# A change to a kernel

A Trainium2 kernel in raw Bass. Each change is traced through the code before it is run; then its result is given, and at the end why.

## The inputs

From the reference program:

~~~python
D_MODEL = 1024
BATCH = 1
SEQ = 512
DEPTH = 1
DEC_BATCH = 1
DEC_SEQ = 1024
PAST_LEN = 128
D_MIX = D_MODEL
A_WIDTH = D_MIX // 2
B_WIDTH = D_MIX - A_WIDTH
CHUNK = 128
A_HEADS = 4
A_HEAD_DIM = A_WIDTH // A_HEADS
POOL_WINDOWS = (2, 4, 8, 16)
B_GROUPS = len(POOL_WINDOWS)
B_GROUP_DIM = B_WIDTH // B_GROUPS
N_GROUPS = 4
EXPERTS_PER_GROUP = 8
N_EXPERTS = N_GROUPS * EXPERTS_PER_GROUP
TOP_K = 2
D_EXPERT = D_MODEL // 2
ROW_BLOCK = 128
N_MOD = 6
LN_EPS = 1e-5
ALPHA = (2.0 * DEPTH) ** 0.25
BETA = (8.0 * DEPTH) ** -0.25
kernel_name = "hybrid_sgu_pool_hmoe_encoder"
_drawn_inputs = setup_inputs
def setup_inputs(seed: int = 0) -> dict:
    key = jax.random.key(seed)
    ks = jax.random.split(key, 26)
    L = DEPTH
    def nrm(k, shape, s):
        return jax.random.normal(k, shape, jnp.float32) * s
    return {
        "x_prompt": nrm(ks[0], (BATCH, SEQ, D_MODEL), 1.0),
        "x_sample": nrm(ks[1], (DEC_BATCH, DEC_SEQ, D_MODEL), 1.0),
        "c_prompt": nrm(ks[2], (BATCH, D_MODEL), 1.0),
        "c_sample": nrm(ks[3], (DEC_BATCH, D_MODEL), 1.0),
        "w_ada": nrm(ks[4], (L, D_MODEL, N_MOD * D_MODEL), D_MODEL ** -0.5),
        "b_ada": nrm(ks[5], (L, N_MOD * D_MODEL), 0.02),
        "w_in": nrm(ks[6], (L, D_MODEL, 2 * A_WIDTH + B_WIDTH), D_MODEL ** -0.5),
        "v_norm_g": 1.0 + nrm(ks[7], (L, A_WIDTH), 0.02),
        "v_norm_b": nrm(ks[8], (L, A_WIDTH), 0.02),
        "w_spatial": nrm(ks[9], (L, A_HEADS, CHUNK, CHUNK), CHUNK ** -0.5),
        "b_spatial": 1.0 + nrm(ks[10], (L, A_HEADS, CHUNK), 0.1),
        "w_pool": nrm(ks[11], (L, B_GROUPS, B_GROUP_DIM, B_GROUP_DIM), B_GROUP_DIM ** -0.5),
        "pool_scale": 1.0 + nrm(ks[12], (L, B_WIDTH), 0.1),
        "w_out": nrm(ks[13], (L, D_MIX, D_MODEL), BETA * D_MIX ** -0.5),
        "ln1_g": 1.0 + nrm(ks[14], (L, D_MODEL), 0.02),
        "ln1_b": nrm(ks[15], (L, D_MODEL), 0.02),
        "w_route_group": nrm(ks[16], (L, D_MODEL, N_GROUPS), D_MODEL ** -0.5),
        "b_route_group": nrm(ks[17], (L, N_GROUPS), 0.01),
        "w_route_expert": nrm(ks[18], (L, D_MODEL, N_EXPERTS), D_MODEL ** -0.5),
        "b_route_expert": nrm(ks[19], (L, N_GROUPS, EXPERTS_PER_GROUP), 0.01),
        "w_gate_up": nrm(ks[20], (L, N_EXPERTS, D_MODEL, 2 * D_EXPERT), D_MODEL ** -0.5),
        "w_down": nrm(ks[21], (L, N_EXPERTS, D_EXPERT, D_MODEL), BETA * D_EXPERT ** -0.5),
        "ln2_g": 1.0 + nrm(ks[22], (L, D_MODEL), 0.02),
        "ln2_b": nrm(ks[23], (L, D_MODEL), 0.02),
    }
def setup_inputs(seed=0):
    import zlib
    import numpy as np
    out = dict(_drawn_inputs(seed))
    spreads = {}
    factors = {'v_norm_g': 5.944,
     'v_norm_b': 8.0,
     'b_route_group': 20.694,
     'b_route_expert': 13.566,
     'ln2_g': 7.961,
     'ln2_b': 8.214,
     'b_spatial': 3.036,
     'pool_scale': 2.76}
    for name, (base, spread) in spreads.items():
        noise = np.random.default_rng([zlib.crc32(name.encode()), seed]).standard_normal(out[name].shape)
        drawn = base * np.exp(spread * noise) if base else spread * noise
        out[name] = __import__('jax').numpy.asarray(drawn.astype(out[name].dtype))
    for name, factor in factors.items():
        out[name] = (out[name] * factor).astype(out[name].dtype)
    return out
~~~

## The kernel

This version passes the check below. Parts that the changes do not touch are left out, as marked.

~~~python
from contextlib import ExitStack
import concourse.bass as bass
from concourse import mybir
F32 = mybir.dt.float32
F32R = mybir.dt.float32r
I32 = mybir.dt.int32
ACT = mybir.ActivationFunctionType
ALU = mybir.AluOpType
AX = mybir.AxisListType
P = 128
D = 1024
KD = D // P
SEQS = (512, 1024)
T = sum(SEQS)
NT = T // P
# ... lines 16 to 19 left out
NG = 4
EPG = 8
NE = NG * EPG
# ... lines 23 to 78 left out
def encoder(nc, ins, outs):
    ctx = ExitStack()
    with ctx:
# ... lines 82 to 90 left out
            def take(self, name, shape, dt=F32):
                n = 4
                for s in shape[1:]:
                    n *= s
                t = nc.alloc_sbuf_tensor_at(name, list(shape), dt, offset=self.at)
                self.at += (n + 31) // 32 * 32
                assert self.at <= top, (name, self.at - top)
                return t
# ... lines 99 to 133 left out
        router_w = r.take("router_w", [P, KD, NG + NE])
        router_b = r.take("router_b", [P, NG + NE])
# ... lines 136 to 138 left out
        logits = r.take("logits", [P, NT, NG + NE])
# ... lines 140 to 145 left out
        ident = r.take("ident", [P, P])
# ... lines 147 to 161 left out
        PB0 = r.at
        pbuf = r.take("pbuf", [P, len(WINDOWS), PW])
        AB0 = r.at
        assert PB0 == C0 + 1312 + 40 * KB
        abuf = r.take("abuf", [P, len(WINDOWS), PW])
        SP0 = r.at
        w_spT = r.take("w_spT", [P, HEADS, P])
        s_off = r.take("s_off", [P, HEADS, P])
        mod_rows = [Region(r.at - 2 * KB + KB * s).take(f"mod_rows{s}", [P, ADA_N // 4]) for s in range(2)]
        w_pool = r.take("w_pool", [P, len(WINDOWS), P])
        c_in = r.take("c_in", [2 * KD, P])
        c_act = r.take("c_act", [2 * KD, P])
        col_rows = r.take("col_rows", [NCOL, P])
        cols = r.take("cols", [P, NCOL])
        mod = r.take("mod", [P, 2, CB])
        gain1 = r.take("gain1", [P, 2, KD])
        v_stat = r.take("v_stat", [P, 6])
        v_mv = r.take("v_mv", [P, 2])
        v_rstd = r.take("v_rstd", [P, 1])
        edge_i = r.take("edge_i", [P, EDGE])
        edge_w = r.take("edge_w", [P, 2, len(WINDOWS), EDGE])
# ... lines 183 to 188 stand in the diff
        z2_h = [r.take(f"z2_h{s}", [P, KD, P], F32R) for s in range(2)]
        z2_l = [r.take(f"z2_l{s}", [P, KD, P], F32R) for s in range(2)]
        g1b = r.take("g1b", [P, D])
        sc2b = r.take("sc2b", [P, D])
        sh2b = Region(PB0).take("sh2b", [P, D])
        ln_g = r.take("ln_g", [P, D])
        ln_b = r.take("ln_b", [P, D])
        w_mid = Region(W0).take("w_mid", [P, KD, 3, AW])
        w_col = Region(W0 + 48 * KB).take("w_col", [P, KD, 3, AW])
        def halves(t):
            return t[:].rearrange("p (a n) -> p a n", a=2)
        g1b, sc2b, sh2b = [[halves(b), w_col[:, 2 * j + 2:2 * j + 4, 1, :]] for j, b in enumerate((g1b, sc2b, sh2b))]
        ln_g2, ln_b2 = halves(ln_g), halves(ln_b)
        gain_tmp, squares1 = w_mid[:, 4:6, 1, :], w_mid[:, 6:8, 1, :]
        xr = Region(XS0).take("xr", [P, D])
        res = [w_col[:, 0:2, 1, :], halves(Region(V0).take("res", [P, D]))]
        h2 = Region(AB0).take("h2", [P, D])
        g2_rows = Region(AB0).take("g2_rows", [2, D])
        h2T = Region(SP0).take("h2T", [P, KD, P])
        r = Region(Z0 + 8 * KB)
        tri = r.take("tri", [P, P])
# ... lines 210 to 217 left out
        both = r.take("both", [P, 2, NE])
        earlier = r.take("earlier", [P, 2, NE])
# ... lines 220 to 222 left out
        g_b = r.take("g_b", [P, 2, NG])
# ... lines 224 to 265 left out
        g_a = r.take("g_a", [P, NT, NG])
# ... lines 267 to 316 left out
        ps = [ctx.enter_context(nc.psum_tensor(f"bank{b}", [P, 512], F32)) for b in range(8)]
        mod_d = nc.dram_tensor("mod_rows", (2, NMOD * D), F32).ap()
        h2_d = nc.dram_tensor("h2_rows", (1 + T, D), F32).ap()
        x1_d = nc.dram_tensor("x1_rows", (T, D), F32).ap()
        y_d = nc.dram_tensor("y_rows", (PAIRS, D), F32).ap()
        x_in = (ins["x_prompt"][0], ins["x_sample"][0])
        y_out = (outs[0][0], outs[1][0])
        def x_rows(q, t):
            return x_in[q][bass.ds((t - SEQ_TILES[q][0]) * P, P), :]
        def bcast(row, n):
            return row.to_broadcast([P, n])
        w_ada = ins["w_ada"][0].rearrange("(k p) n -> p k n", p=P)
        w_in = ins["w_in"][0].rearrange("(k p) n -> p k n", p=P)
        w_out = ins["w_out"][0].rearrange("(k p) n -> p k n", p=P)
        w_gu = ins["w_gate_up"][0].rearrange("e (k p) n -> e p k n", p=P)
        w_dn = ins["w_down"][0].rearrange("e (k p) n -> e p k n", p=P)
        S = {n: sem(n) for n in (
            "c_loaded rows_loaded small_loaded sp_rows_loaded wsp_loaded ident_made c_silu cT_made c_ready mod_init"
            " colsT_made cols_ready wspT_made wspT_ready rowsum_made rowsum_ready off_made off_ready"
            " edge_iota spl_ones"
            " x_loaded xT_made x0_ready x0_used ada_first ada_made mod_row mod_cols mod_made"
            " k_mod k_high k_low win_h_made win_l_made h_ready hT_h_made hT_l_made"
            " late_made late_row rows_added0 rows_added1 g2_loaded g2_made g2_row g2_added"
            " u_made u_gelu v_made v_gelu v_stats v_rs v_normed p_made p_copied p_kept s_made a_ready"
# ... lines 341 to 347 stand in the diff
            " y_idx y_scattered"
            " last_loaded y_half y_summed f_gated f_taken f_stats f_rstd_made f_gained f_ready f_diag f_summed f_copied f_stored"
            " dve_steps pool_steps dve_carrier pool_carrier sp_carrier"
        ).split()}
        ada_loaded = [sem(f"ada_loaded{s}") for s in range(ADA0_SLOTS)]
        win_loaded = [sem(f"win_loaded{s}") for s in range(WIN_SLOTS)]
        wout_loaded = [sem(f"wout_loaded{j}") for j in range(KD // 2)]
        gu_loaded = [sem(f"gu_loaded{c}") for c in range(4)]
        y_loaded = [sem(f"y_loaded{s}") for s in range(F_SLOTS)]
        x1_loaded = [sem(f"x1_loaded{g}") for g in range(2)]
        dn_loaded = [sem(f"dn_loaded{c}") for c in range(2)]
        def gu_slot(buf, e, c):
            n = (4 * e + c) % GU_SLOTS
            return buf[:, n, :, :] if isinstance(n, int) else buf[:, bass.ds(n, 1), :, :].rearrange("p a k n -> p (a k) n")
        def dn_slot(buf, e, c):
            n = (2 * e + c) % DN_SLOTS
            return buf[:, n, :, :] if isinstance(n, int) else buf[:, bass.ds(n, 1), :, :].rearrange("p a k n -> p (a k) n")
        def z_cols(pair, s):
            return z2T[:, Z_AT[pair], :, s * P:(s + 1) * P]
        def late_slot(n):
            return n % 2 if n < N_LATE - 1 else 0
        def late_by(i, where):
# ... lines 370 to 374 left out
        def _(sp):
# ... lines 376 to 435 left out
            for dst, src in ((router_w[:, :, 0:NG], ins["w_route_group"][0].rearrange("(k p) n -> p k n", p=P)),
                             (router_w[:, :, NG:NG + NE], ins["w_route_expert"][0].rearrange("(k p) n -> p k n", p=P)),
                             (router_b[:, 0:NG], bcast(ins["b_route_group"], NG)),
                             (router_b[:, NG:NG + NE], bcast(ins["b_route_expert"].rearrange("a g e -> a (g e)"), NE))):
# ... lines 440 to 526 left out
            def refill(i, first=False):
# ... lines 528 to 532 left out
                if first:
# ... lines 534 to 541 left out
                if not first:
# ... lines 543 to 548 left out
            refill(0, first=True)
# ... lines 550 to 557 left out
                load_x1(t)
            sp.wait_ge(S["gu_used"], 4 * n_blocks)
            sp.wait_ge(S["g2_added"], 16)
            for dst, src in ((g2b[0], mod_d[0:1, 5 * D:6 * D]), (g2b[1], mod_d[1:2, 5 * D:6 * D]),
                             (ln2_g, ins["ln2_g"]), (ln2_b, ins["ln2_b"])):
                sp.dma_start(dst[:], bcast(src, D)).then_inc(S["last_loaded"], 16)
            sp.wait_ge(S["y_scattered"], n_blocks * 16)
            for t in range(NT):
                s = t % F_SLOTS
                if t >= F_SLOTS:
                    sp.wait_ge(S["y_summed"], 2 * (t - F_SLOTS + 1))
                for part in ((slice(0, 512), slice(512, D)) if t == 0 else (slice(0, D),)):
                    sp.dma_start(y0[s][:, part], y_d[bass.ds(t * P, P), part]).then_inc(y_loaded[s] if part.start == 0 else S["y_half"], 16)
                    sp.dma_start(y1[s][:, part], y_d[bass.ds(T + t * P, P), part]).then_inc(y_loaded[s] if part.start == 0 else S["y_half"], 16)
                if 3 <= t < 6:
                    load_x1(2 * t)
                    load_x1(2 * t + 1)
        @block.gpsimd
        def _(pool):
            st = Steps(pool, S["pool_steps"], S["pool_carrier"])
            st.done(pool.memset(ident[:], 0.0))
            st.sync()
# ... lines 580 to 585 stand in the diff
            pool.memset(sp_l[:], 1.0).then_inc(S["spl_ones"], 1)
            def power(t):
                pool.wait_ge(S["v_stats"], t + 1)
                nc.gpsimd.tensor_tensor(v_rstd[:], v_mv[:, 1:2], half_neg[:], ALU.pow).then_inc(S["v_rs"], 1)
            def add_rows(i, where):
                if (i, where) in POINTS:
                    n = POINTS.index((i, where))
                    c = 2 * D + n * ADA_N
                    pool.wait_ge(S["late_row"], n + 1)
                    if n >= 2:
                        pool.wait_ge(S[f"rows_added{n % 2}"], 64 * (n // 2))
                    rows, w = (open_rows if n < N_OPEN else late_rows)[n % 2], ADA_N // 4
                    for j in range(4):
                        nc.gpsimd.dma_start(mod_d[:, c + j * w:c + (j + 1) * w], rows[32 * j:32 * j + 2, :], accum_op=ALU.add).then_inc(S[f"rows_added{n % 2}"], 16)
            def routing_consts():
                pool.wait_ge(S["z2_l_made"], 2)
                pool.memset(ones[:], 1.0).then_inc(S["rt_consts"], 1)
                pool.memset(earlier[:, 0, :], 0.0).then_inc(S["rt_consts"], 1)
                st.done(pool.memset(tri[:], 1.0))
                st.sync()
                nc.gpsimd.affine_select(out=tri[:], in_=tri[:], compare_op=ALU.is_gt, fill=0.0, base=0,
                                        pattern=[[1, P]], channel_multiplier=-1).then_inc(S["rt_consts"], 1)
# ... lines 608 to 634 left out
            def gather(i, first=False):
                if not first:
                    pool.wait_ge(S["gathered"], 16 * i)
                    pool.wait_ge(S["xgT_made"], i)
                nc.gpsimd.tensor_copy(g_idx[:], table_g[:, bass.ds(0 if first else column(i), 1)]).then_inc(S["idx_ready"], 1)
# ... lines 640 to 659 left out
            gather(0, first=True)
# ... lines 661 to 684 left out
        def _(act):
# ... lines 686 to 689 left out
            nc.scalar.activation(c_cols[:], c_ps, ACT.Copy).then_inc(S["c_ready"], 1)
            def copy_x0(b):
                first = 1 if b % 2 == 0 else 0
                nc.scalar.activation(h_raw[0][:, 4 * (b % 2) + first:4 * (b % 2) + 4, b // 2 * P:(b // 2 + 1) * P],
                                     ps[b][:, first * P:].rearrange("p (k m) -> p k m", k=4 - first), ACT.Copy).then_inc(S["x0_ready"], 1)
            def high_h(t):
                half = slice(t % 2 * P, (t % 2 + 1) * P)
                act.wait_ge(S["h_ready"], t - 1)
                nc.scalar.activation(hT_h[t // 2 % 2][:, :, half], h_raw[t // 2 % 2][:, :, half], ACT.Copy).then_inc(S["hT_h_made"], 1)
            def mod_row_out(k):
# ... lines 700 to 702 left out
                nc.scalar.activation(mod_rows[k % 2][0:98, :], ps[6 + k % 2][0:98, 0:ADA_N // 4], ACT.Copy).then_inc(S["mod_row"], 1)
            def high_win(k):
                act.wait_ge(win_loaded[k % WIN_SLOTS], 16 * (k // WIN_SLOTS + 1))
                for part in ((slice(0, AW), slice(AW, 3 * AW)) if k == 0 else (slice(0, 3 * AW),)):
                    nc.scalar.activation(win_h[:, k, part], win_raw[k % WIN_SLOTS][:, part], ACT.Copy).then_inc(S["win_h_made"], 1)
            def k_high(k):
                act.wait_ge(S["k_mod"], k + 1)
                nc.scalar.activation(hT_h[0][:, k, :], h_raw[0][:, k, :], ACT.Copy).then_inc(S["k_high"], 1)
            def open_row(n):
                act.wait_ge(S["ada_made"], KD + n + 1)
                nc.scalar.activation(open_rows[n][0:98, :], ps[6 + n][0:98, 0:ADA_N // 4], ACT.Copy).then_inc(S["late_row"], 1)
            mod_row_out(0)
            act.wait_ge(S["colsT_made"], 1)
            nc.scalar.activation(cols[:], ps[7][:, 0:NCOL], ACT.Copy).then_inc(S["cols_ready"], 1)
# ... lines 717 to 735 left out
            def row_out(i, where):
                if (i, where) in POINTS:
# ... lines 738 to 741 left out
                    nc.scalar.activation(late_rows[n % 2][0:98, :], ps[POINT_BANK[where]][0:98, 0:ADA_N // 4], ACT.Copy).then_inc(S["late_row"], 1)
# ... lines 743 to 750 left out
            def copy_p(i, b):
                act.wait_ge(S["p_made"], 2 * i + b + 1)
                act.wait_ge(S["p_kept"], i)
                nc.scalar.activation(pbuf[:, 2 * b:2 * b + 2, HALO:HALO + PT], ps[2 + b][:].rearrange("p (k m) -> p k m", k=2), ACT.Copy).then_inc(S["p_copied"], 1)
            def high_z(t, s, pair):
                if not (isinstance(t, int) and t < 2):
                    act.wait_ge(S["mix_made"], t - 1)
                nc.scalar.activation(z2_h[s][:], z_cols(pair, s), ACT.Copy).then_inc(S["z2_h_made"], 1)
            def high_wout(b):
                for j in range(KD // 2):
                    act.wait_ge(wout_loaded[j], 16 * (b + 1))
                    nc.scalar.activation(wout_h[:, 2 * j:2 * j + 2, 2 * b, :], wout_raw[:, 2 * j:2 * j + 2, 2 * b, :], ACT.Copy).then_inc(S["wout_h_made"], 1)
# ... lines 763 to 772 left out
            nc.scalar.activation(w_spT[:], ps[4][:].rearrange("p (h q) -> p h q", h=HEADS), ACT.Copy).then_inc(S["wspT_ready"], 1)
            act.wait_ge(S["rowsum_made"], 1)
            nc.scalar.activation(sp_r[0:1, :], ps[5][0:1, :], ACT.Copy, scale=-2.0).then_inc(S["rowsum_ready"], 1)
            for i in range(1, NP):
# ... lines 777 to 781 left out
                if i == 1:
                    act.wait_ge(S["off_made"], 1)
                    nc.scalar.activation(s_off[:], ps[4][:].rearrange("p (h q) -> p h q", h=HEADS), ACT.Copy).then_inc(S["off_ready"], 1)
# ... lines 785 to 791 left out
                    high_z(1, 1, 0)
                copy_p(i, 0)
                row_out(i, "p1")
                if i < NP - 1:
                    high_h(2 * i + 2)
                else:
                    high_wout(0)
                copy_p(i, 1)
                row_out(i, "p3")
                if i < NP - 1:
                    high_h(2 * i + 3)
                gelu_v(2 * i)
                if i == NP - 1:
                    high_wout(1)
                gelu_v(2 * i + 1)
            def square(t):
                act.wait_ge(S["shift_ready"], t + 1)
                nc.scalar.activation(squares1, res[t % 2], ACT.Square, bias=mv[:, 0:1], accum_out=stat[:, 1:2]).then_inc(S["res_normed"], 1)
            def copy_h2T(t):
                act.wait_ge(S["h2T_made"], t + 1)
                if t >= 1:
                    act.wait_ge(S["logit_made"], t)
# ... lines 814 to 819 stand in the diff
                    act.wait_ge(S["b_copied"], NP)
                    act.wait_ge(S["fb_copied"], 2)
                if t == 2:
                    copy_h2T(0)
                if t < NT - 2:
                    high_z(t + 2, t % 2, t // 2 + 1)
# ... lines 826 to 831 stand in the diff
            def high_dn(e, c):
                act.wait_ge(dn_loaded[c], 16 * (e + 1))
                nc.scalar.activation(dn_slot(dn_h, e, c), dn_slot(dn_raw, e, c), ACT.Copy).then_inc(S["dn_split_h"], 1)
            def silu(i):
                act.wait_ge(S["gu_used"], 4 * i + 4)
                if not (isinstance(i, int) and i == 0):
                    act.wait_ge(S["act_ready"], i)
                nc.scalar.activation(act_s[:], ps[0][:], ACT.Silu).then_inc(S["silu_made"], 1)
            def high_aT(i):
                act.wait_ge(S["aT_e_made"], i + 1)
                nc.scalar.activation(aT_h[:], ps[4][:].rearrange("p (k m) -> p k m", k=KE), ACT.Copy).then_inc(S["aT_h_made"], 1)
            def high_xT(i):
                act.wait_ge(S["xgT_made"], i + 1)
                for b in range(2):
                    last = nc.scalar.activation(xT_h[:, 4 * b:4 * b + 4, :], ps[2 + b][:].rearrange("p (k m) -> p k m", k=4), ACT.Copy)
                last.then_inc(S["xT_h_made"], 1)
            act.sem_inc(S["y_ready"], 1)
            def take_y(i):
                act.wait_ge(S["dn_used"], 2 * i + 2)
                act.wait_ge(S["y_scattered"], 16 * i + 16)
                for b in range(2):
                    last = nc.scalar.activation(y_sb[:, 512 * b:512 * (b + 1)], ps[5 + b][:], ACT.Copy)
# ... lines 854 to 867 left out
            for b in range(2):
                nc.scalar.activation(g2_rows[:, b * AW:(b + 1) * AW], ps[b][0:2, :], ACT.Copy).then_inc(S["g2_row"], 1)
# ... lines 870 to 876 left out
            def expert_block(i, first=False):
# ... lines 878 to 881 left out
                if first:
# ... lines 883 to 887 left out
                if first:
# ... lines 889 to 896 left out
            expert_block(0, first=True)
# ... lines 898 to 901 left out
            for t in range(NT):
                for c in range(2):
                    last = nc.scalar.activation(diag[:, c, t, :], ident[:], ACT.Copy, scale=wts[:, c, t:t + 1])
# ... lines 905 to 907 left out
            for b in range(2):
                nc.scalar.activation(last_h[:, 512 * b:512 * (b + 1)], ps[5 + b][:], ACT.Copy, scale=last_w[:, 0:1]).then_inc(S["w_act"], 1)
# ... lines 910 to 912 left out
            def f_copy(t):
                i = PE_TILES.index(t)
                for b in range(2):
                    act.wait_ge(S["f_summed"], 2 * i + b + 1)
                    nc.scalar.activation(fin[t][:, 512 * b:512 * (b + 1)], ps[2 * (t % F_BANKS) + b][:], ACT.Copy).then_inc(S["f_copied"], 1)
                act.wait_ge(S["f_copied"], 2 * i + 2)
                f_store(t)
            for t in range(NT):
                act.wait_ge(S["f_taken"], t + 1)
                nc.scalar.activation(f_mean[:, t:t + 1], f_sum[:, t:t + 1], ACT.Copy, scale=-1.0 / D).then_inc(S["f_stats"], 1)
                act.wait_ge(S["f_stats"], 2 * t + 1)
                nc.scalar.activation(squares[:], fin[t][:], ACT.Square, bias=f_mean[:, t:t + 1], accum_out=f_sqsum[:, t:t + 1]).then_inc(S["f_stats"], 1)
                if t >= 3 and t - 3 not in PE_TILES:
                    act.wait_ge(S["f_ready"], t - 2)
                    f_store(t - 3)
                if t - 1 in PE_TILES:
                    act.wait_ge(S["f_rstd_made"], t)
                    nc.scalar.activation(diag_r[:, PE_TILES.index(t - 1), :], ident[:], ACT.Copy, scale=f_rstd[:, t - 1:t]).then_inc(S["f_diag"], 1)
                if t - 2 in PE_TILES:
                    f_copy(t - 2)
            act.wait_ge(S["f_ready"], NT - 1 - len(PE_TILES))
            f_store(NT - 2)
            for b in range(2):
                act.wait_ge(S["f_ready"], NT - len(PE_TILES) + b)
                f_store(NT - 1, 512 * b, 512 * (b + 1))
            act.wait_ge(S["f_stored"], 16 * (NT + 1))
        @block.vector
        def _(dve):
            st = Steps(dve, S["dve_steps"], S["dve_carrier"])
            nv = nc.vector
# ... lines 943 to 948 stand in the diff
                st.done(nv.tensor_scalar(edge_w[:, 1, g, :], edge_i[:], -1.0, float(EDGE + w // 2), ALU.mult, ALU.add))
            st.sync()
            for g, w in enumerate(WINDOWS):
                st.done(nv.tensor_scalar(edge_w[:, 1, g, :], edge_w[:, 1, g, :], float(w), None, ALU.min))
            st.sync()
            st.done(nv.reciprocal(edge_w[:], edge_w[:]))
            st.sync()
            def high_gain(lo):
                st.done(nv.tensor_scalar(gain1[:, :, lo:lo + 1], mod[:, :, KD + lo:KD + lo + 1], 1.0, None, ALU.add))
                st.sync()
            def low_win(k):
                dve.wait_ge(S["win_h_made"], k + 2)
                part = slice(AW if k == 0 else 0, 3 * AW)
                nv.tensor_tensor(win_l[:, k, part], win_raw[k % WIN_SLOTS][:, part], win_h[:, k, part].bitcast(F32), ALU.subtract).then_inc(S["win_l_made"], 1)
            def low_win_u():
                dve.wait_ge(S["win_h_made"], 1)
                nv.tensor_tensor(win_l[:, 0, 0:AW], win_raw[0][:, 0:AW], win_h[:, 0, 0:AW].bitcast(F32), ALU.subtract).then_inc(S["x0_used"], 1)
            def modulate_k(pair, k, src):
                return nv.tensor_scalar(h_raw[pair][:, k, :], src, gain1[:, 0, k:k + 1], mod[:, 0, k:k + 1], ALU.mult, ALU.add)
            def mods(k):
                dve.wait_ge(S["mod_cols"], k + 1)
# ... lines 970 to 1043 left out
            def pool_p(i):
# ... lines 1045 to 1054 left out
                for e, here, first in ((0, i in FIRST_PAIRS, 0), (1, i in LAST_PAIRS, PT - EDGE)):
                    if here:
                        for g, w in enumerate(WINDOWS):
                            c = slice(first + HALO - w // 2, first + HALO - w // 2 + EDGE)
                            st.done(nv.tensor_tensor(abuf[:, g, c], abuf[:, g, c], edge_w[:, e, g, :], ALU.mult))
                        st.sync()
                        for g, w in enumerate(WINDOWS):
                            c = slice(first + HALO - w // 2, first + HALO - w // 2 + EDGE)
                            st.done(nv.tensor_tensor(abuf[:, g, c], abuf[:, g, c], pbuf[:, g, first + HALO:first + HALO + EDGE], ALU.subtract))
# ... lines 1064 to 1134 left out
                    dve.wait_ge(S["x1_stored"], 16 * (t - 1))
                for b in range(2):
                    st.done(nv.tensor_tensor(res[t % 2][:, b, :], ps[2 * (t % 2) + b][:], g1b[q][:, b, :], ALU.mult))
                st.sync()
                dve.wait_ge(S["xr_loaded"], 16 * (t + 1))
                nv.scalar_tensor_tensor(res[t % 2], halves(xr), ALPHA, res[t % 2], ALU.mult, ALU.add, accum_out=stat[:, 0:1]).then_inc(S["res_ready"], 1)
                dve.wait_ge(S["res_ready"], t + 1)
                nv.tensor_scalar(mv[:, 0:1], stat[:, 0:1], -1.0 / D, None, ALU.mult).then_inc(S["shift_ready"], 1)
            def h2_out(t, q):
                dve.wait_ge(S["res_normed"], t + 1)
                nv.tensor_scalar(mv[:, 1:2], stat[:, 1:2], 1.0 / D, EPS, ALU.mult, ALU.add).then_inc(S["var_ready"], 1)
                dve.wait_ge(S["shift_ready"], t + 1)
                if t >= 1:
                    dve.wait_ge(S["h2_stored"], 16 * t)
                    dve.wait_ge(S["h2T_made"], t)
                st.done(nv.scalar_tensor_tensor(halves(h2), res[t % 2], mv[:, 0:1], sc2b[q], ALU.add, ALU.mult))
                dve.wait_ge(S["rstd_ready"], t + 1)
                st.sync()
                nv.scalar_tensor_tensor(halves(h2), halves(h2), rstd[:, 0:1], sh2b[q], ALU.mult, ALU.add).then_inc(S["h2_ready"], 1)
            def x1_out(t):
                st.done(nv.scalar_tensor_tensor(res[t % 2], res[t % 2], mv[:, 0:1], ln_g2, ALU.add, ALU.mult))
                st.sync()
# ... lines 1157 to 1163 stand in the diff
                st.sync()
                step(nv.tensor_reduce(em[:], tmp, AX.X, ALU.max))
                step(nv.tensor_tensor(dst, tmp, em[:, :, None].to_broadcast([P, 2, n]), how))
            def select(j):
                a, b = 2 * j, 2 * j + 2
                G, E = logits[:, a:b, 0:NG], logits[:, a:b, NG:NG + NE]
                dve.wait_ge(S["logit_read"], b)
                if j >= 1:
                    dve.wait_ge(S["ranked"], j)
                    st.done(nv.tensor_tensor(earlier[:, 0, :], earlier[:, 1, :], both[:, 1, :], ALU.add))
                step(nv.tensor_reduce(gm[:], G, AX.X, ALU.max))
                first_max(g_b[:], g_b[:], gm, G, NG, ALU.not_equal)
                step(nv.scalar_tensor_tensor(e2[:].rearrange("p t (g e) -> p t g e", g=NG), g_b[:, :, :, None].to_broadcast([P, 2, NG, EPG]), -FAR,
                                             E.rearrange("p t (g e) -> p t g e", g=NG), ALU.mult, ALU.add))
                step(nv.tensor_reduce(v12[:, 0, a:b], e2[:], AX.X, ALU.max))
                first_max(oh[:, 0], e_t[:], v12[:, 0, a:b], e2[:], NE)
                step(nv.scalar_tensor_tensor(e2[:], oh[:, 0], -2 * FAR, e2[:], ALU.mult, ALU.add))
                step(nv.tensor_reduce(v12[:, 1, a:b], e2[:], AX.X, ALU.max))
                first_max(oh[:, 1], e_t[:], v12[:, 1, a:b], e2[:], NE)
                nv.tensor_tensor(both[:], oh[:, 0], oh[:, 1], ALU.add).then_inc(S["sel_ready"], 1)
                dve.wait_ge(S["sel_ready"], 2 * j + 1)
                nv.tensor_tensor(earlier[:, 1, :], earlier[:, 0, :], both[:, 0, :], ALU.add).then_inc(S["sel_ready"], 1)
# ... lines 1186 to 1259 left out
            step(nv.tensor_reduce(gmax[:], logits[:, :, 0:NG], AX.X, ALU.max))
            st.done(nv.tensor_tensor(g_a[:], logits[:, :, 0:NG], gmax[:, :, None].to_broadcast([P, NT, NG]), ALU.subtract))
# ... lines 1262 to 1309 left out
            def expert_block(i, first=False, second=False):
# ... lines 1311 to 1322 left out
                if first:
# ... lines 1324 to 1330 left out
            expert_block(0, first=True)
# ... lines 1332 to 1388 left out
        def _(pe):
            mm = nc.tensor.matmul
            def warm(bank, n):
                for _ in range(n):
                    mm(ps[bank][:, 0:P], ident[:], ident[:], start=True, stop=True)
            def three(out, lh, ll, rh, rl, start, stop):
                mm(out, lh, rh, start=start, stop=False)
                mm(out, lh, rl, start=False, stop=False)
                return mm(out, ll, rh, start=False, stop=stop)
            def transposes(t, banks, x):
                for k in range(KD):
                    last = nc.tensor.transpose(ps[banks + k // 4][:, (k % 4) * P:(k % 4 + 1) * P], x[:, k * P:(k + 1) * P], ident[:])
                last.then_inc(S["xT_made"], 1)
            def chunk(bank, j, part, k, s, start, stop):
                out, c = ps[bank + j // 2][:, j % 2 * PT:(j % 2 + 1) * PT], slice(part * AW + j * P, part * AW + (j + 1) * P)
                mm(out, win_h[:, k, c], hT_h[s][:, k, :], start=start, stop=False)
                mm(out, win_h[:, k, c], hT_l[s][:, k, :], start=False, stop=False)
                return mm(out, win_l[:, k, c], hT_h[s][:, k, :], start=False, stop=stop)
# ... lines 1407 to 1409 left out
            def ada0_mm(k):
# ... lines 1411 to 1420 left out
                for kk in range(KD):
                    for j in range(4):
                        last = mm(ps[6 + k % 2][32 * j:32 * j + 2, 0:w], c_cols[:, kk, :], ada0_raw[slot][:, kk, j * w:(j + 1) * w],
                                  start=kk == 0, stop=kk == KD - 1)
                last.then_inc(S["ada_made"], 1)
            def mod_columns(k):
                pe.wait_ge(S["mod_row"], k + 1)
                for a in range(2):
                    pick_rows = ident[0:98, :].rearrange("p (c a m) -> p a c m", c=2, a=2)[:, a, :, 0:2]
                    last = mm(ps[6 + k % 2][64 * a:64 * (a + 1), 0:4], mod_rows[k % 2][0:98, :], pick_rows, start=True, stop=True)
                last.then_inc(S["mod_cols"], 1)
            def next_pair(k, bank):
                if k == 0:
                    pe.wait_ge(S["x_loaded"], 64)
                for a, x in enumerate((xs, xs_b)):
                    last = nc.tensor.transpose(ps[bank][:, PT + a * P:PT + (a + 1) * P], x[:, k * P:(k + 1) * P], ident[:])
                if k >= KD - 2:
                    last.then_inc(S["xT_made"], 1)
            def late_mm(i, where):
                if (i, where) in POINTS:
# ... lines 1441 to 1443 left out
                    for kk in range(KD):
                        for j in range(4):
                            last = mm(ps[POINT_BANK[where]][32 * j:32 * j + 2, 0:w], c_cols[:, kk, :], ada_raw[slot][:, kk, j * w:(j + 1) * w],
                                      start=kk == 0, stop=kk == KD - 1)
                    last.then_inc(S["late_made"], 1)
            def spatial(i):
                pe.wait_ge(S["v_normed"], 2 * i + 2)
                for h in range(HEADS):
                    for a in range(2):
                        c = h % 2 * PT + a * P
                        last = mm(ps[4 + h // 2][:, c:c + P], v_sb[:, a, h * P:(h + 1) * P], w_spT[:, h, :], start=True, stop=True)
                last.then_inc(S["s_made"], 1)
            def spatial_weights(j):
                if j == 0:
                    pe.wait_ge(S["wsp_loaded"], 16)
                    pe.wait_ge(S["v_gelu"], 2)
                    for h in range(HEADS):
                        last = nc.tensor.transpose(ps[4][:, h * P:(h + 1) * P], w_spT[:, h, :], ident[:])
                    last.then_inc(S["wspT_made"], 1)
                elif j == 1:
                    pe.wait_ge(S["wspT_ready"], 1)
                    mm(ps[5][0:1, :], half_neg[:], w_spT[:].rearrange("p h q -> p (h q)"), start=True, stop=True).then_inc(S["rowsum_made"], 1)
                elif j == 2:
                    pe.wait_ge(S["rowsum_ready"], 1)
                    pe.wait_ge(S["sp_rows_loaded"], 32)
                    for h in range(HEADS):
                        last = mm(ps[4][:, h * P:(h + 1) * P], sp_l[:, h * P:(h + 1) * P], sp_r[:, h * P:(h + 1) * P], start=True, stop=True)
# ... lines 1471 to 1473 left out
            def w_pool_mm(i):
                pe.wait_ge(S["pooled"], i + 1)
                lo = pooled_from(i)
                for g, w in enumerate(WINDOWS):
                    c = g % 2 * PT + EDGE
                    last = mm(ps[6 + g // 2][:, c + lo:c + PT - EDGE], w_pool[:, g, :], abuf[:, g, lo + HALO - w // 2:PT - EDGE + HALO - w // 2], start=True, stop=True)
                last.then_inc(S["b_made"], 1)
            def edge_mm(bank):
                for g, w in enumerate(WINDOWS):
                    last = mm(ps[bank][:, g * EDGE:(g + 1) * EDGE], w_pool[:, g, :], abuf[:, g, PT - EDGE + HALO - w // 2:PT + HALO - w // 2], start=True, stop=True)
                last.then_inc(S["fb_made"], 1)
            pe.wait_ge(S["ident_made"], 1)
            pe.wait_ge(S["c_silu"], 1)
            nc.tensor.transpose(ps[4][:, 0:2 * KD], c_act[:], ident[0:2 * KD, 0:2 * KD]).then_inc(S["cT_made"], 1)
# ... lines 1488 to 1494 left out
            nc.tensor.transpose(ps[7][:, 0:NCOL], col_rows[:], ident[0:NCOL, 0:NCOL]).then_inc(S["colsT_made"], 1)
            transposes(1, 2, xs_b)
            mod_columns(0)
            for k in range(KD):
# ... lines 1499 to 1501 left out
                first, end = k == 0, k == KD - 1
                if first:
                    pe.wait_ge(S["x0_ready"], 3)
                for j in range(4):
                    last = chunk(0, j, 0, k, 0, first and j % 2 == 0, end and j % 2 == 1)
# ... lines 1507 to 1516 left out
                if first:
                    pe.wait_ge(S["win_l_made"], 1)
                for half in range(2):
                    last = v_part(half, k, 0, first, end)
                    if end:
                        last.then_inc(S["v_made"], 1)
                if first:
                    pe.wait_ge(S["x0_ready"], 4)
                for j in range(4):
                    last = chunk(2, j, 2, k, 0, first and j % 2 == 0, end and j % 2 == 1)
# ... lines 1527 to 1561 left out
                    last.then_inc(S["p_made"], 1)
                    pe.wait_ge(S["a_ready"], i)
                    late_mm(i, ("p1", "p3")[b])
                    if i < NP - 1:
                        t = 2 * i + 2 + b
                        pe.wait_ge(S["x_loaded"], 16 * (t + 1))
                        if b == 0:
                            pe.wait_ge(S["b_copied"], i)
                        else:
                            pe.wait_ge(S["h_ready"], t - 2)
                        transposes(t, 6, xs)
                for half in range(2):
                    pe.wait_ge(S["late_row"], late_by(i, ("p1", "p3")[half]))
                    for k in range(KD):
                        last = v_part(half, k, s, k == 0, k == KD - 1)
                    last.then_inc(S["v_made"], 1)
            def h2_transposes(t):
                pe.wait_ge(S["h2_ready"], t + 1)
                if not (isinstance(t, int) and t == 0):
                    pe.wait_ge(S["h2T_copied"], t)
                if t >= 3 and t % 2 == 1:
                    pe.wait_ge(S["rank_read"], (t - 1) // 2)
# ... lines 1584 to 1596 stand in the diff
                if b == 1:
                    last.then_inc(S["mix_made"], 1)
            def route(t):
                pe.wait_ge(S["h2T_copied"], t + 1)
# ... lines 1601 to 1608 stand in the diff
                pe.wait_ge(S["sel_ready"], 2 * j + 2)
                mm(out, tri[:], both[:].rearrange("p t e -> p (t e)"), start=True, stop=False)
                mm(out, ones[:], earlier[:].rearrange("p t e -> p (t e)"), start=False, stop=True).then_inc(S["ranked"], 1)
            def pick(j):
                for c in range(2):
                    for t in range(2):
                        pe.wait_ge(S["pick_ready"], 5 * j + 2 * c + t + 2)
                        last = mm(ps[7][:, 0:COLS], pick_in[:, c, t, :], pick_v[:, c, t, :], start=j + c + t == 0, stop=j == 5 and c + t == 2)
                last.then_inc(S["picked"], 1)
            def g2_part(n0, n1):
                pe.wait_ge(S["g2_loaded"], 32)
                pe.wait_ge(S["res_ready"], NT - 1)
                for n in range(n0, n1):
                    b, k = n // KD, n % KD
                    last = mm(ps[b][0:2, :], c_cols[:, k, :], g2_raw[b][:, k, :], start=k == 0, stop=k == KD - 1)
                if n1 == 2 * KD:
                    last.then_inc(S["g2_made"], 1)
            pe.wait_ge(S["u_gelu"], 2 * NP)
            for b in range(2):
                mix_half(0, b, first=True)
            spatial(NP - 1)
            pe.wait_ge(S["b_copied"], NP - 1)
            w_pool_mm(NP - 1)
            mix_half(1, 0)
            pe.wait_ge(S["b_copied"], NP)
# ... lines 1634 to 1644 stand in the diff
                    pick((t - 5) // 2)
                mix_half(t, 1)
                if t == 2:
                    pe.wait_ge(S["fb_copied"], 2)
                    route(0)
                h2_transposes(t - 1)
            g2_part(0, 1)
            rank(4)
            route(NT - 2)
            g2_part(1, 4)
            h2_transposes(NT - 1)
            g2_part(4, 5)
            route(NT - 1)
            pick(4)
            g2_part(5, 8)
            rank(5)
            pe.wait_ge(S["list_dve"], 1)
            mm(ps[5][0:NE, 0:EBLK], total[:], ones[:, 0:EBLK], start=True, stop=True).then_inc(S["list_pe"], 1)
            g2_part(8, 10)
            pick(5)
            pe.wait_ge(S["list_dve"], 2)
            mm(ps[5][0:TAB, 0:NE + 1], nblk_w[:], tri[0:NE, 0:NE + 1], start=True, stop=True).then_inc(S["list_pe"], 1)
            g2_part(10, 13)
            pe.wait_ge(S["list_dve"], 3)
            for v in range(2):
                last = mm(ps[5][0:1, v * TAB:(v + 1) * TAB], e_col[:, v:v + 1], ident[0:TAB, 0:TAB], start=True, stop=True)
            last.then_inc(S["list_pe"], 1)
            g2_part(13, 16)
            def x_transposes(i):
# ... lines 1674 to 1676 left out
                for k in range(KD):
                    last = nc.tensor.transpose(ps[2 + k // 4][:, (k % 4) * P:(k % 4 + 1) * P], xg[:, k * P:(k + 1) * P], ident[:])
# ... lines 1679 to 1694 left out
            def a_transposes_e(i):
# ... lines 1696 to 1698 left out
                for k in range(KE):
                    last = nc.tensor.transpose(ps[4][:, k * P:(k + 1) * P], act_s[:, k * P:(k + 1) * P], ident[:])
# ... lines 1701 to 1713 left out
            def down_last():
# ... lines 1715 to 1718 left out
                for b in range(2):
                    n = slice(512 * b, 512 * (b + 1))
                    for k in range(2):
                        mm(ps[5 + b][:], aT_h[:, k, :], w_h[:, k, n], start=k == 0, stop=False)
                        mm(ps[5 + b][:], aT_h[:, k, :], w_l[:, k, n], start=False, stop=False)
                pe.wait_ge(S["aT_l_made"], last_block + 1)
                for b in range(2):
                    n = slice(512 * b, 512 * (b + 1))
                    for k in range(2):
                        last = mm(ps[5 + b][:], aT_l[:, k, :], w_h[:, k, n], start=False, stop=False)
# ... lines 1729 to 1747 left out
            nc.tensor.transpose(ps[7][:, 0:P], row_sel[:], ident[:]).then_inc(S["list_pe"], 1)
            down(last_block, NE - 1, (1,))
            pe.wait_ge(S["list_dve"], 7)
            mm(ps[7][:, 0:2 * NT], row_selT[:], wts[:].rearrange("p c t -> p (c t)"), start=True, stop=True).then_inc(S["list_pe"], 1)
            pe.wait_ge(S["dn_split_l"], 2 * NE)
            pe.wait_ge(S["w_act"], 2)
            for t in range(NT):
# ... lines 1755 to 1758 left out
                for b in range(2):
# ... lines 1760 to 1762 left out
                    mm(ps[bank + b][:], diag[:, 0, t, :], y0[slot][:, n], start=True, stop=False)
                    mm(ps[bank + b][:], diag[:, 1, t, :], y1[slot][:, n], start=False, stop=False)
                    if t == 0:
                        pe.wait_ge(S["list_dve"], 9 + b)
                    mm(ps[bank + b][:], onehot[:, t, :], last_h[:, n], start=False, stop=False)
                    mm(ps[bank + b][:], onehot[:, t, :], last_l[:, n], start=False, stop=True).then_inc(S["y_summed"], 1)
            for i, t in enumerate(PE_TILES):
                pe.wait_ge(S["f_diag"], i + 1)
                pe.wait_ge(S["f_gained"], t + 1)
                for b in range(2):
                    n, out = slice(512 * b, 512 * (b + 1)), ps[2 * (t % F_BANKS) + b][:]
                    mm(out, ones_row[:], ln2_b[0:1, n], start=True, stop=False)
                    mm(out, diag_r[:, i, :], fin[t][:, n], start=False, stop=True).then_inc(S["f_summed"], 1)
# ... lines 1776 to 1793 left out
~~~

## The check

Each version is built for the chip and then run in the instruction-level simulator with its race detector on. The run must end, and the outputs must be finite and agree with the reference within bounds. A version can fail by a data race, a semaphore race, a deadlock, NaN or inf, wrong values, a read of memory that it has not written, or a refusal by the build. The simulator fills memory that was never written with NaN and refuses most reads of bytes that still belong to an earlier tile. The race detector takes semaphore waits and drains, with what follows from them, as order. Queue order serves between TensorE's matmuls and transposes, except in the row-tile case below; on another engine it does not order a compute instruction's write after an earlier compute instruction's read, whatever the distance. It also counts as data races, when nothing orders them, two engines on one PSUM bank and 32-partition quadrant, reads included; two matmuls from different row tiles of one tiling mode into one bank and quadrant; and two Pool instructions in which different Q7 cores both read or both write the same 16 partitions, the cores being counted from each operand's start partition. A wait on an engine's compute instruction covers its earlier compute instructions. Most reads of SBUF or PSUM bytes last written under another tensor's name are refused, padding included.

## Change 1, to the kernel above

~~~diff
--- before.py
+++ after.py
@@ -183,6 +183,8 @@
         stat = r.take("stat", [P, 2])
         mv = r.take("mv", [P, 2])
         rstd = r.take("rstd", [P, 1])
+        lT = r.take("lT", [P, P])
+        fold = r.take("fold", [P, NG + NE])
         assert C1 == C0 + 1312
         assert r.at <= TOP0
         r = Region(C1)
@@ -341,7 +343,7 @@
             " pooled b_made b_copied fb_made fb_copied"
             " mod2_loaded xr_loaded wout_h_made wout_l_made z2_h_made z2_l_made mix_made res_normed"
             " res_ready var_ready rstd_ready shift_ready x1_ready x1_stored h2_ready h2_stored h2T_made h2T_copied"
-            " logit_made logit_read"
+            " logit_made logit_read fold_made lT_zeroed lT_made lT_copied"
             " rt_consts sel_ready ranked rank_read pick_ready picked tab_ready eid_ready list_pe list_dve w_act"
             " idx_ready gathered xgT_made xT_h_made xT_l_made gu_split_h gu_split_l dn_split_h"
             " dn_split_l gu_used dn_used silu_made act_ready aT_e_made aT_h_made aT_l_made y_ready"
@@ -580,6 +582,7 @@
             nc.gpsimd.affine_select(out=ident[:], in_=ident[:], compare_op=ALU.not_equal, fill=1.0, base=0,
                                     pattern=[[-1, P]], channel_multiplier=1).then_inc(S["ident_made"], 1)
             st.done(pool.memset(half_neg[:], -0.5))
+            pool.memset(lT[:], 0.0).then_inc(S["lT_zeroed"], 1)
             nc.gpsimd.iota(edge_i[:], pattern=[[1, EDGE]], base=0, channel_multiplier=0,
                            allow_small_or_imprecise_dtypes=True).then_inc(S["edge_iota"], 1)
             pool.wait_ge(S["ada_made"], KD + N_OPEN)
@@ -814,6 +817,15 @@
                 for b in range(2):
                     last = nc.scalar.activation(h2T[:, 4 * b:4 * b + 4, :], ps[4 + b][:].rearrange("p (k m) -> p k m", k=4), ACT.Copy)
                 last.then_inc(S["h2T_copied"], 1)
+            def copy_lT(t):
+                act.wait_ge(S["lT_made"], t)
+                if t == 1:
+                    act.wait_ge(S["lT_zeroed"], 1)
+                else:
+                    act.wait_ge(S["logit_made"], t)
+                for g in range(2):
+                    last = nc.scalar.activation(lT[g * P // 2:g * P // 2 + NG + NE, :], ps[6][g * P // 2:g * P // 2 + NG + NE, 0:P], ACT.Copy)
+                last.then_inc(S["lT_copied"], 1)
             for t in range(NT):
                 if t == NT - 4:
                     act.wait_ge(S["a_ready"], NP)
@@ -826,6 +838,8 @@
                 if t >= 2:
                     copy_h2T(t - 1)
                 square(t)
+                if 2 <= t < NT - 1:
+                    copy_lT(t - 1)
             def high_gu(e, c):
                 act.wait_ge(gu_loaded[c], 16 * (e + 1))
                 nc.scalar.activation(gu_slot(gu_h, e, c), gu_slot(gu_raw, e, c), ACT.Copy).then_inc(S["gu_split_h"], 1)
@@ -943,6 +957,8 @@
             def step(ins):
                 st.done(ins)
                 st.sync()
+            dve.wait_ge(S["ident_made"], 1)
+            nv.tensor_tensor(fold[:], ident[:, 0:NG + NE], ident[:, P // 2:P // 2 + NG + NE], ALU.add).then_inc(S["fold_made"], 1)
             dve.wait_ge(S["edge_iota"], 1)
             for g, w in enumerate(WINDOWS):
                 st.done(nv.tensor_scalar(edge_w[:, 0, g, :], edge_i[:], float(w // 2), float(w), ALU.add, ALU.min))
@@ -1157,7 +1173,7 @@
                 nv.scalar_tensor_tensor(res[t % 2], res[t % 2], rstd[:, 0:1], ln_b2, ALU.mult, ALU.add).then_inc(S["x1_ready"], 1)
             def logits_out(t):
                 dve.wait_ge(S["logit_made"], t + 1)
-                nv.tensor_tensor(logits[:, t, :], ps[5 if t == NT - 1 else 6][:, 0:NG + NE], router_b[:], ALU.add).then_inc(S["logit_read"], 1)
+                nv.tensor_tensor(logits[:, t, :], ps[5][:, 0:NG + NE] if t == NT - 1 else ps[6][:, 2 * P:2 * P + NG + NE], router_b[:], ALU.add).then_inc(S["logit_read"], 1)
             def first_max(dst, tmp, mx, src, n, how=ALU.is_equal):
                 for a in range(2):
                     st.done(nv.scalar_tensor_tensor(tmp[:, a, :], src[:, a, :], mx[:, a:a + 1], rev[:, 0:n], ALU.is_ge, ALU.mult))
@@ -1584,13 +1600,15 @@
                 for k in range(KD):
                     last = nc.tensor.transpose(ps[4 + k // 4][:, (k % 4) * P:(k % 4 + 1) * P], h2[:, k * P:(k + 1) * P], ident[:])
                 last.then_inc(S["h2T_made"], 1)
-            def mix_half(t, b, first=False):
+            def mix_half(t, b, first=False, between=None):
                 s = t % 2
                 if b == 0:
                     pe.wait_ge(S["z2_l_made"], t + 1)
                     if t >= 2:
                         pe.wait_ge(S["res_ready"], t - 1)
                 for k in range(KD):
+                    if between is not None and k == KD // 2:
+                        route_parts(between)
                     if first:
                         pe.wait_ge(S["wout_l_made"], KD // 2 * b + k // 2 + 1)
                     last = three(ps[2 * s + b][:], z2_h[s][:, k, :], z2_l[s][:, k, :], wout_h[:, k, 2 * b, :], wout_l[:, k, 2 * b, :], k == 0, k == KD - 1)
@@ -1601,8 +1619,22 @@
                 if 1 <= t < NT - 1:
                     pe.wait_ge(S["logit_read"], t)
                 for k in range(KD):
-                    last = mm(ps[5 if t == NT - 1 else 6][:, 0:NG + NE], h2T[:, k, :], router_w[:, k, :], start=k == 0, stop=k == KD - 1)
+                    last = mm(ps[5][:, 0:NG + NE] if t == NT - 1 else ps[6][:, 2 * P:2 * P + NG + NE], h2T[:, k, :], router_w[:, k, :], start=k == 0, stop=k == KD - 1)
                 last.then_inc(S["logit_made"], 1)
+            def route_parts(t):
+                pe.wait_ge(S["h2T_copied"], t + 1)
+                if t > 1:
+                    pe.wait_ge(S["lT_copied"], t - 1)
+                for k in range(KD):
+                    g = k % 2 * P // 2
+                    last = mm(ps[6][g:g + NG + NE, 0:P], router_w[:, k, :], h2T[:, k, :], start=k < 2, stop=k >= KD - 2)
+                last.then_inc(S["lT_made"], 1)
+            def route_sum(t):
+                if t == 1:
+                    pe.wait_ge(S["fold_made"], 1)
+                pe.wait_ge(S["lT_copied"], t)
+                pe.wait_ge(S["logit_read"], t)
+                mm(ps[6][:, 2 * P:2 * P + NG + NE], lT[0:P // 2 + NG + NE, :], fold[0:P // 2 + NG + NE, :], start=True, stop=True).then_inc(S["logit_made"], 1)
             def rank(j):
                 out = ps[4][:, 0:2 * NE]
                 pe.wait_ge(S["h2T_copied"], min(2 * j + 3, NT))
@@ -1634,11 +1666,11 @@
             edge_mm(6)
             mix_half(1, 1)
             for t in range(2, NT):
-                mix_half(t, 0)
+                mix_half(t, 0, between=t - 2 if t >= 3 else None)
                 if t == 2:
                     h2_transposes(0)
                 else:
-                    route(t - 2)
+                    route_sum(t - 2)
                 if t >= 4 and t % 2 == 0:
                     rank(t // 2 - 2)
                 if t >= 5 and t % 2 == 1:
~~~

### Trace

1. The diff in order.
- SBUF: `lT` [128,128] (512 B) and `fold` [128,36] (144 B) are taken after `rstd`.
- Semaphores: `fold_made lT_zeroed lT_made lT_copied` are added.
- Pool: a memset zeroes `lT`.
- ACT: `copy_lT(t)` copies bank 6, partitions 0:36 and 64:100, columns 0:128, into `lT`. It is called for t-1 after `square(t)`, with t = 2..10.
- DVE: `fold` is built from `ident`. `logits_out` reads `ps[6][:, 256:292]` instead of columns 0:36, and bank 5 for the last tile.
- PE: `mix_half` gets a `between` hook at k = 4. `route` moves to the new columns. `route_parts` and `route_sum` are new. The loop uses them for tiles 1..9.

2. Space. The growth is 512 + 160 = 672 bytes after 32-byte rounding. `assert C1 == C0 + 1312` does not contain `r.at`; only `assert r.at <= TOP0` does, and `TOP0` is in a part left out. No total can be formed.

3. Arithmetic. `g = k % 2 * P // 2` is 0 for even k and 64 for odd k. Output `ps[6][g:g+36, 0:128]` = `router_w[:, k, :]`ᵀ `h2T[:, k, :]`, expert by token. `fold[p, n]` is 1 at p = n and p = 64+n. With `lT[0:100, :]` stationary, `route_sum` gives out[m, n] = lT[n, m] + lT[64+n, m], the sum of even and odd k. Shapes are [100,128] and [100,36], giving [128,36]. The values agree with the old logits up to summation order.

4. Accumulation bits. Could `start=k < 2` clear the other half? The Trainium skill's PSUM page says `first_mm` clears a bank by the 32-partition quadrants written. M = 36 at partition 0 covers quadrants 0 and 1; at 64 it covers 2 and 3. The two starts are disjoint. The surrounding `mix_half` group is in banks 0 to 3. `route_sum` starts only after the parts have stopped. Both parts use 128 contraction rows, so they are column tiles rather than different row tiles. That closes.

5. Is `lT` fully written before `route_sum` reads rows 0:100? Pool writes all 128 rows; ACT writes 0:36 and 64:100. `copy_lT(1)` waits `lT_zeroed` 1, and PE waits `lT_copied` 1, which follows ACT's wait. Rows 36:63 are zero under the same name. `fold` is ordered by `ident_made` 1 on DVE and `fold_made` 1 at t = 1 on PE. No unwritten byte is read.

6. Reuse of `lT`. `copy_lT(2)` waits `logit_made` 2. `route(0)` gives 1 and `route_sum(1)` gives 2, so its read of `lT` is finished. At the last trip `copy_lT(9)` waits 9, which comes from `route_sum(8)`. The overwrite is ordered.

7. Counts and deadlock. `between` is 1..9 for t = 3..11, `copy_lT` runs 1..9, `route_sum` 1..9. `route(10)` then makes `logit_made` 11 and `route(11)` 12. ACT at iteration t waits `lT_made` t-1, made in PE iteration t+1; that matmul half needs `h2T_copied` t, from `copy_h2T(t-1)` earlier in the same ACT iteration, and `res_ready` t, from the residual of tile t-1. PE iteration t needs `lT_copied` t-2, from ACT iteration t-1. The printed lines show no cycle.

8. Bank 6 between PE and ACT. `copy_lT(t)` reads after `lT_made` t. The next PE write there is `route_sum(t)`, which waits `lT_copied` t. After `route_sum(9)`, `route(10)` waits `logit_read` 10. PE against ACT is ordered.

9. Bank 6 between PE and DVE. `logits_out(t-1)` reads all partitions of `ps[6]`, columns 256:292, and increments `logit_read` to t. The old `route(t)` waited `logit_read` t before writing bank 6. Now `route_sum(t)` has `pe.wait_ge(S["logit_read"], t)`, but `route_parts(t)`, which writes the same bank earlier, waits only `h2T_copied` t+1 and `lT_copied` t-1. Do different columns excuse it? No: the PSUM page counts a collision by bank and quadrant, not by address.

10. Does another wait carry `logit_read` t to `route_parts(t)`? Take t = 1. PE runs `route(0)` (`logit_made` 1), `h2_transposes(1)`, then `mix_half(3, 0, between=1)`. Waits met: `h2_ready` 2, `z2_l_made` 4, `res_ready` 2, `h2T_copied` 2. `copy_h2T(1)` on ACT waits `logit_made` 1, which shows the matmul's end rather than the DVE read. `h2_ready` 2 comes from `h2_out(1)` and `res_ready` 2 from the residual of tile 1; neither body contains the logits read. They would cover it only if `logits_out(0)` stood ahead of them in the DVE stream; those calls are left out.

11. A middle trip, t = 5, in PE iteration 7. `logits_out(4)` must precede. PE has passed `rank(1)` in iteration 6, whose `sel_ready` 4 shows `logit_read` 4, one short of 5. `h2_transposes(5)` waits `rank_read` 2, the read of rank 1, which covers `logits_out(4)` only if that read stands ahead of it in the unprinted DVE order. Its `logit_made` 5 comes from `route_sum(4)` in PE iteration 6, ahead of `mix_half(6, 1)`, while `h2_ready` 6 needs only the residual of tile 5. The last trip, t = 9, has the same waits.

12. The second side of the same gap: `copy_lT(t)` is an ACT read of bank 6 that follows `lT_made` t, with no `logit_read` wait either. At t = 1 DVE's `logits_out(0)` can still be reading then, and reads against reads on one bank and quadrant count too.

13. Legality. The ACT reads start at partitions 0 and 64. `fold` has two SBUF inputs, both starting in quadrant 0, so the VectorE quadrant hazard does not arise. The Pool memset touches SBUF only.

14. Weighing. Values, accumulation bits, `lT` reuse and counts close. The exposed place is `route_parts(t)` writing bank 6 against `logits_out(t-1)`, with the guard standing only in `route_sum`. No printed wait orders the pair; the unprinted DVE order could still supply it. A data race on the PSUM bank is the likelier forecast.

Verdict before the run: it fails with a data race (chance of passing: 36 in 100).

### Result

The version failed with a data race.

~~~text
PsumBankConflict: PSUM bank conflict (core 0): DVE READ(bank6) and the earlier PE WRITE(bank6) both use PSUM bank 6, partitions 0-31, and nothing orders them: the earlier instruction is PE instruction #2486 and engine DVE is only synchronized with PE instructions through #2459.
Prior Instruction I-6818 :  PE Matmult out=[dt.float32@bank6_set:[[512, 36], [1, 128]]] in=[dt.float32@h2T_135_set+768:[[1024, 128], [1, 128]], dt.float32@router_w_74_set+216:[[288, 128], [1, 36]]] start_tensor_calc=False stop_tensor_calc=True tile_size=(128, 64) tile_position=(0, 0) 
Current Instruction I-2885 : DVE TensorTensor wait:S[logit_made]>=1 out=[dt.float32@logits_76_set:[[432, 128], [1, 36]]] in=[dt.float32@bank6_set+256:[[512, 128], [1, 36]], dt.float32@router_b_75_set:[[36, 128], [1, 36]]] op=AluOpType.add  update:S[logit_read]++1
~~~

## Trying a fix

Steps 9 and 10 found it: I-2885 is `logits_out(0)`'s bank 6 read, and I-6818, with offsets 768 and 216, is `route_parts(1)` at k = 6, PE #2486. `route_parts` needs its own `logit_read` wait; that also orders `copy_lT`'s read, step 12's pair.

~~~diff
--- before.py
+++ after.py
@@ -1626,4 +1626,5 @@
                 if t > 1:
                     pe.wait_ge(S["lT_copied"], t - 1)
+                pe.wait_ge(S["logit_read"], t)
                 for k in range(KD):
                     g = k % 2 * P // 2
~~~

Each `route_parts(t)` now follows `logits_out(t-1)`, and `copy_lT(t)` follows through `lT_made`. Counts and space stay unchanged. `logits_out(t-1)` itself waits only `logit_made` t, from the previous PE iteration, and `mix_half(t+2, 0)` increments nothing, so the earlier wait adds no cycle over the old `route(t)`. The left-out DVE order, with the new path through `square`, could still hide a deadlock; that is the smaller risk. Chance of passing: 88 in 100.

The patched version passed the check.

The run confirms the cure; the patched version was not run on a chip. It gives up the overlap of `route_parts(t)` with the read in `logits_out(t-1)`. The later `logit_read` wait in `route_sum` is now implied. The `lT_copied` t-1 wait in `route_parts` was implied before the patch too, because `route_sum(t-1)` waits for the same count earlier on PE. The forecast's "increments nothing" is false: through the hook `mix_half(t+2, 0)` increments `lT_made`, but only after the new wait. No deadlock showed.

## Why change 1 failed

The check counts two engines on one bank and quadrant as a conflict, so separate columns do not help. Before the change, `route` waited `logit_read` t ahead of its first write to bank 6, and that protected the DVE read. By the PSUM page, an overlap on trn2 raises `PSUM_COLLISION` and can return wrong data, so the fault is real on a chip when the accesses overlap (not run).

The trace in hindsight. The trace's forecast was right. Step 9 decided it, with step 10 testing t = 1, the trip the message reports.

Step 11 is false in "`h2_ready` 6 needs only the residual of tile 5": `h2_out(5)` also waits `res_normed` 6, `h2_stored` 80, `h2T_made` 5 and `rstd_ready` 6. None of these names the logits read; the finding stands for t = 1, the trip the message reports.

Steps 10 and 14 left open the DVE order, which is in left-out lines. For tile 0 the message settles it: nothing orders the pair. Step 2 rested on the unprinted `TOP0`; the run shows that the build accepted the space.

The second exposure, in step 12, is gone in the patched version: `lT_made` t now follows `logit_read` t.

To carry over. When a change places an access to a PSUM bank ahead of the wait that kept it apart from another engine's access, check that some wait, direct or through others, still orders the two on every quadrant they share, even where the columns differ or both only read.
